# A change to a kernel

A Trainium2 kernel in raw Bass for eight cores. Each change is traced through the code before it is run; then its result is given, and at the end why.

## The inputs

From the reference program:

~~~python
D_MODEL = 1024
BATCH = 4
SEQ = 4096
DEPTH = 1
GRID_W = 64
HEAD_DIM = 64
N_NA_HEADS = D_MODEL // 128
NA_WIDTH = N_NA_HEADS * HEAD_DIM
WIN_H = 8
WIN_W = 16
N_FOURIER_GROUPS = 4
FOURIER_WIDTH = D_MODEL // 2
FOURIER_GROUP_DIM = FOURIER_WIDTH // N_FOURIER_GROUPS
IN_WIDTH = 3 * NA_WIDTH + FOURIER_WIDTH + 2 * D_MODEL
D_FF = 4 * D_MODEL
N_MOD = 6
EPS = 1e-6
def setup_inputs(seed: int = 0) -> dict:
    key = jax.random.key(seed)
    ks = jax.random.split(key, 18)
    f32 = jnp.float32
    def nrm(k, shape, fan_in):
        return jax.random.normal(k, shape, f32) * (fan_in ** -0.5)
    L = DEPTH
    return {
        "x": jax.random.normal(ks[0], (BATCH, SEQ, D_MODEL), f32),
        "c": jax.random.normal(ks[1], (BATCH, D_MODEL), f32),
        "norm1_w": 1.0 + 0.05 * jax.random.normal(ks[2], (L, D_MODEL), f32),
        "norm2_w": 1.0 + 0.05 * jax.random.normal(ks[3], (L, D_MODEL), f32),
        "w_ada": nrm(ks[4], (L, D_MODEL, N_MOD * D_MODEL), D_MODEL) * 0.5,
        "b_ada": 0.02 * jax.random.normal(ks[5], (L, N_MOD * D_MODEL), f32),
        "w_in": nrm(ks[6], (L, D_MODEL, IN_WIDTH), D_MODEL),
        "b_in": 0.02 * jax.random.normal(ks[7], (L, IN_WIDTH), f32),
        "q_norm_w": 1.0 + 0.05 * jax.random.normal(ks[8], (L, HEAD_DIM), f32),
        "k_norm_w": 1.0 + 0.05 * jax.random.normal(ks[9], (L, HEAD_DIM), f32),
        "rpb": 0.1 * jax.random.normal(ks[10], (L, N_NA_HEADS, 2 * WIN_H - 1, 2 * WIN_W - 1), f32),
        "w_na_out": nrm(ks[11], (L, NA_WIDTH, D_MODEL), NA_WIDTH),
        "w_fn_out": nrm(ks[12], (L, FOURIER_WIDTH, D_MODEL), FOURIER_WIDTH),
        "b_fn_out": 0.02 * jax.random.normal(ks[13], (L, D_MODEL), f32),
        "w_o": nrm(ks[14], (L, D_MODEL, D_MODEL), D_MODEL),
        "w_mlp_in": nrm(ks[15], (L, D_MODEL, D_FF), D_MODEL),
        "w_mlp_out": nrm(ks[16], (L, D_FF, D_MODEL), D_FF),
    }
~~~

## The kernel

This version passes the check below. Parts that the changes do not touch are left out, as marked.

~~~python
import contextlib
import numpy as np
import ml_dtypes
import concourse.bass as bass
import concourse.mybir as mybir
from concourse.bass_utils import run_bass_kernel_spmd
F32 = mybir.dt.float32
BF16 = mybir.dt.bfloat16
AF = mybir.ActivationFunctionType
ALU = mybir.AluOpType
AX = mybir.AxisListType
EPS = 1e-6
KB = 1024
ARENA_BYTES = 206 * KB
NEG = -30000.0
LAG = 2
BT_PARTS = (((0, 1280, 256, 256), (256, 128, 256, 512)), ((0, 1408, 128, 256), (128, 128, 384, 512)))
BT_HEAD = 896
ZORD = [0, 32] + list(range(1, 32))
def phase_a_steps():
    qkv = [(kind, idx) for idx in range(4) for kind in "qkv"]
    fold = [x for i in range(8) for x in (qkv[i], ("w", i))] + [("b", 0)] + qkv[8:]
    last = ["q0", "k0", "v0", "q1", "k1", "v1", "q2", "k2", "m0", "q3", "k3", "v2", "K0", "K1", "V0", "K2", "K3", "m1",
            "V1", "v3"]
    groups = [["q0", "q1", "q2", "k0", "q3", "k1", "v0", "k2", "v1", "k3", "v2", "v3"],
              [kind + str(idx) for kind, idx in fold], [kind + str(idx) for kind, idx in qkv], last]
    order = [(g, name) for g, names in enumerate(groups) for name in names]
    base = [[g for g, _ in order].index(i) for i in range(4)]
    inject = {}
    def put(i, *what):
        inject.setdefault(i, []).append(what)
    cost = {"w": 0.2, "b": 0.2, "K": 0.5, "V": 0.5}
    at = [0]
    for _, name in order:
        at.append(at[-1] + cost.get(name[0], 1))
    def ahead(t):
        return max(1, next(i for i, u in enumerate(at) if u >= min(t, at[-1])))
    halo = next(i for i, (_, name) in enumerate(order) if name == "K0")
    due = [(q, at[base[q // 2]] - 2 - 5 * (1 - q % 2)) for q in range(2, 8)] + [(8, at[halo] - 2), (9, at[-1] - 4.5), (10, at[-1])]
    for q, t in due:
        put(ahead(t - 7.5), "S", 2 * q)
        put(ahead(t - 6.5), "S", 2 * q + 1)
        put(ahead(t - 5), "L", q)
        put(ahead(t - 4.2), "D", q)
        if q <= 8:
            put(ahead(t - 1.5), "B", q, 0)
            put(ahead(t), "B", q, 1)
    for h in range(8):
        put(base[2] - 3 + 3 * h, "E", h)
    steps = [("B", 0, 0), ("B", 0, 1), ("B", 1, 0), ("B", 1, 1)]
    pend, seen, j = {}, set(), 0
    for p in range(len(order) + LAG):
        steps += inject.get(p, [])
        if p < len(order):
            g, name = order[p]
# ... lines 56 to 76 left out
        for t, h, at in ((0, 0, 1), (0, 1, 3), (1, 0, 7), (1, 1, 9)):
            fill[b + at].append(("V", M, t, h, 0))
            fill[b + at + 1].append(("V", M, t, h, 1))
        for t, e, at in ((0, 0, 6), (0, 1, 7), (1, 0, 11), (1, 1, 12)):
# ... lines 81 to 91 left out
def build_program():
    nc = bass.Bass("TRN2", target_bir_lowering=False)
    def din(name, shape, dt=F32):
        return nc.dram_tensor(name, list(shape), dt, kind="ExternalInput").ap()
# ... lines 96 to 111 left out
    out_d = nc.dram_tensor("out", [2048, 1024], F32, kind="ExternalOutput").ap()
    S_d = nc.dram_tensor("scr_rows", [64, 64, 512], BF16, kind="Internal").ap()
    S_v = S_d.rearrange("(k h) n c -> k (h n) c", h=2)
    win_v = win_d.rearrange("(kc p) n -> p kc n", p=128)
    wuT_v = wuT_d.rearrange("(g p) n -> p g n", p=128)
    wada_v = wada_d.rearrange("(kc p) n -> p kc n", p=128)
    wna_v = wna_d.rearrange("(a p) n -> p a n", p=128)
# ... lines 119 to 124 left out
    STEPS = phase_a_steps()
    PROJ = [s for s in STEPS if s[0] == "P"]
    NP = len(PROJ)
    QK = [s for s in PROJ if s[5] >= 0]
    NQ = len(QK)
    KJ = [s[5] for s in QK if s[2] == "k"]
    NK = len(KJ)
    EVP = {s[1]: n + 1 for n, s in enumerate(s for s in PROJ if s[5] < 0)}
    FIRST = {kind: min(s[1] for s in PROJ if s[2] == kind) for kind in "qkvwbm"}
    PM = [s[1] for s in PROJ if s[2] == "m"]
    PWB = max(s[1] for s in PROJ if s[2] in "wb")
    ITEMS = [(lp, h) for lp in range(16) for h in range(8)]
    FILL = filler()
    STEPS16 = [(qt, tb) for qt in range(4) for tb in range(4)]
    BEG, END, EVA, EVD = {}, {}, {}, {}
    def use_ends(key, by_act):
        END[key] = len(END) + 1
        if by_act:
            EVA[key] = len(EVA) + 1
        else:
            EVD[key] = len(EVD) + 1
    for it in range(129):
# ... lines 147 to 158 left out
    AT = {n: key for key, n in BEG.items()}
    es = contextlib.ExitStack()
    with es:
        arena = es.enter_context(nc.sbuf_tensor("arena", [128, ARENA_BYTES // 2], BF16))
        PS_all = es.enter_context(nc.psum_tensor("ps_all", [128, 4096], F32))
        def sem(name):
            return es.enter_context(nc.semaphore(name))
        def V(off, shape, dt):
            n = int(np.prod(shape[1:]))
            esz = 2 if dt == BF16 else 4
            off = int(off)
            assert off % 4 == 0 and off + n * esz <= ARENA_BYTES, (off, shape)
            v = arena[0:shape[0], off // 2:(off + n * esz) // 2]
            if dt == F32:
                v = v.bitcast(F32)
            if len(shape) == 3:
                v = v.rearrange("p (a b) -> p a b", a=shape[1])
            elif len(shape) == 4:
                v = v.rearrange("p (a b c) -> p a b c", a=shape[1], b=shape[2])
            return v
        def bank(k):
            return PS_all[:, k * 512:(k + 1) * 512]
        def pair(k):
            return PS_all[:, k * 1024:(k + 1) * 1024]
        def bank_bf(k):
            return bank(k).bitcast(BF16)
        def bc(ap, shape):
            return ap.to_broadcast(list(shape))
# ... lines 187 to 202 left out
        stat = V(2688, [128, 64], F32)
# ... lines 204 to 208 left out
        wada_buf = [V((14 + i * 8) * KB, [128, 8, 512], BF16) for i in range(4)]
        hT_own = V(14 * KB, [128, 8, 2048], BF16)
        qT = V(46 * KB, [128, 4, 2048], BF16)
        kT = V(62 * KB, [128, 4, 2304], BF16)
        hTh = V(80 * KB, [128, 8, 256], BF16)
        Vaug = V(86 * KB, [128, 18, 8, 65], BF16)
        btab = V(105 * KB, [128, 4, 2 * BT_HEAD], BF16)
        btab_h = V(105 * KB, [128, 8, BT_HEAD], BF16)
        Wqkv = [V((131 + i * 8) * KB, [128, 8, 512], BF16) for i in range(3)]
        xs = [V((155 + i * 2) * KB, [128, 1024], BF16) for i in range(4)]
        Wup = V(163 * KB, [128, 8, 512], BF16)
        wuT = V(171 * KB, [128, 4, 1024], BF16)
        wada2 = V(171 * KB, [128, 8, 512], BF16)
        xin = [V((179 + i * 4) * KB, [128, 1024], F32) for i in range(3)]
        junk = V(191 * KB, [128, 1024], BF16)
        kf = [V(o * KB, [128, 512], F32) for o in (193, 195)]
        rstd = [V((199 + i * 2) * KB, [128, 512], F32) for i in range(2)]
        sq = [V((203 + i) * KB, [128, 512], BF16) for i in range(3)]
        attT = V(46 * KB, [128, 4, 2048], BF16)
        tmpS = [V(119 * KB + i * 2560, [128, 1280], BF16) for i in range(2)]
        Pb = [V(193 * KB + i * 2560, [128, 1280], BF16) for i in range(3)]
        att = [V(202 * KB + i * KB, [128, 8, 64], BF16) for i in range(2)]
        rec = [V(204 * KB + i * 32, [128, 8], F32) for i in range(2)]
        Ops = [bank(b)[:, 0:260].rearrange("p (a b) -> p a b", a=4) for b in (3, 4)]
        hTs = [V((131 + i * 4) * KB, [128, 8, 256], BF16) for i in range(2)]
        Vb = [V((80 + i) * KB, [128, 512], BF16) for i in range(4)]
        X1b = [V((139 + i * 2) * KB, [128, 2, 512], BF16) for i in range(2)]
        XC_OFF = [155 * KB, 155 * KB + 2560, 155 * KB + 5120, 187 * KB, 187 * KB + 2560]
# ... lines 237 to 239 left out
        YT = V(80 * KB, [128, 4, 2048], BF16)
        Zv = YT.rearrange("p g (b c l) -> p c (g b) l", b=4, c=64)
        WgA = [V(o * KB, [128, 8, 256], BF16) for o in (171, 175, 163, 167)]
        WgB = [V(o * KB, [128, 8, 256], BF16) for o in (143, 139, 131, 135)]
        Wna = V(147 * KB, [128, 4, 1024], BF16)
# ... lines 245 to 260 left out
        xs2 = [V(o * KB, [128, 1024], BF16) for o in (128, 78, 203, 6)]
        junk2 = V(4 * KB, [128, 1024], BF16)
        aTq = [V((187 + i * 8) * KB, [128, 8, 512], BF16) for i in range(2)]
        sqf = [V(o * KB, [128, 512], F32) for o in (128, 78)]
        s_cst, s_sm, s_gbc = sem("cst_in"), sem("smalls_in"), sem("gbc_in")
        s_wa, s_sc, s_rep = [sem(f"wada_in{i}") for i in range(4)], sem("silu"), sem("silu_rep")
        s_mod, s_m1, s_vk, s_ak = sem("mod1_mm"), sem("mod1_ready"), sem("dve_own"), sem("act_own")
        s_win = {k: sem(f"w{k}_in") for k in "qrkvw"}
        s_ss, s_lnx = sem("x_ss"), sem("x_ln")
        s_x, s_rst, s_xs = [sem(f"x_in{i}") for i in range(3)], sem("x_rstd"), sem("xs_ready")
        s_tp, s_tpe, s_tpa = sem("tp_done"), sem("hT_ready"), sem("hT_ready_act")
        s_pj, s_pe_ev = sem("proj_done"), sem("proj_out")
        s_sq, s_bn, s_ln, s_rs, s_qk, s_kw = sem("qk_sq"), sem("qk_sum"), sem("qk_ln"), sem("qk_rstd"), sem("qk_normed"), sem("k_weighted")
        s_twb, s_bt, s_bte, s_wa2, s_m2 = sem("twb_in"), [sem(f"btab_in{i}") for i in range(8)], sem("btab_exp"), sem("wada2_in"), sem("mod2_ready")
        s_S, s_S5, s_ex, s_P, s_PV = sem("scores"), sem("scores_fifth"), sem("exp"), sem("probs"), sem("pv")
        s_rec, s_fin = sem("att_rec"), sem("att_norm")
        s_mu, s_mA, s_mD = sem("spare_mm"), sem("spare_act"), sem("spare_dve")
        s_x1w, s_xc, s_zB = [sem("x1_out0"), sem("x1_out1")], [sem(f"xc_in{i}") for i in range(5)], sem("z_lower")
        s_wna, s_wg, s_wf, s_wfn = sem("wna_in"), [sem(f"wg_in{i}") for i in range(4)], [sem("wf_in0"), sem("wf_in1")], sem("wfn_ready")
        s_mg, s_sa, s_sb, s_t1, s_t2, s_m = sem("mg_mm"), sem("sig_a"), sem("sig_b"), sem("mg_t1"), sem("mg_t2"), sem("mT_ready")
        s_so, s_wo = [sem("wo_in0"), sem("wo_in1")], sem("wo_ready")
        s_xr, s_C, s_acc = [sem(f"xr_in{i}") for i in range(4)], sem("wo_mm"), sem("acc_x1")
        s_xs2, s_tp2, s_h2 = sem("xs2_ready"), sem("tp2_done"), sem("h2T_ready")
        s_w1 = [sem("w1_in0"), sem("w1_in1")]
        s_st2, s_w2 = [sem("w2_in0"), sem("w2_in1")], sem("w2_ready")
        s_u, s_sqf, s_a, s_d, s_ac2, s_out = sem("up_mm"), sem("up_sq"), sem("up_act"), sem("down_mm"), sem("acc_add"), sem("out_done")
        def spare_free(e, key):
            n = BEG[key]
            if n >= 3:
                old = AT[n - 3]
                if old in EVA:
                    e.wait_ge(s_mA, EVA[old])
                else:
                    e.wait_ge(s_mD, EVD[old])
        def spare(key):
            return bank(5 + BEG[key] % 3)
        def pos(t, jj):
            return 512 * t + 128 * jj if jj < 4 else 1024 + 128 * t
        def zcols(k1):
            return Zv[:, k1:k1 + 1] if k1 in (0, 32) else Zv[:, k1:65 - k1:64 - 2 * k1]
        def pe_program(e):
            def mod2(out, i):
                if i in (0, 1, 6, 7):
                    for kc in range(8):
                        ins = e.matmul(out, lhsT=screp[:, kc, :], rhs=wada2[:, kc, :], start=(kc == 0), stop=(kc == 7))
                else:
                    for cb in range(4):
                        for kc in range(8):
                            ins = e.matmul(out[:, cb:cb + 1], lhsT=wada2[:, kc, cb * 128:(cb + 1) * 128],
                                           rhs=scb[:, kc:kc + 1], start=(kc == 0), stop=(kc == 7))
                return ins
            def transposes(q, half):
                b = 2 * q + half
                tp = bank_bf(b if b < 4 else 0)
                e.wait_ge(s_xs, 2 * q + 2)
                if b >= 4:
                    e.wait_ge(s_tpe, b - 2)
                for k in range(4):
                    for t in range(2):
                        kc = 4 * half + k
                        ins = e.transpose(out=tp[:, k * 256 + t * 128:k * 256 + (t + 1) * 128],
                                          in_=xs[(2 * q + t) % 4][:, kc * 128:(kc + 1) * 128], identity=ident)
                ins.then_inc(s_tp)
# ... lines 324 to 387 left out
            def scores(i):
                lp, h = ITEMS[2 * i]
                c1, hp, nt = max(lp + 2, 3), h // 2, 4 if lp < 2 else 5
                if i >= 1:
                    e.wait_ge(s_ex, i)
                for u in range(nt):
                    for t in range(2):
                        jj = u if t == 1 or nt == 4 else (u - 1) % 5
                        pr = slice(64 * t, 64 * t + 64)
                        if t == 1 and jj == 4:
                            e.wait_ge(s_S5, i - 7)
                        ins = e.matmul(PS_all[:, pos(t, jj):pos(t, jj) + 128],
                                       lhsT=kT[pr, hp, (c1 - jj) * 128:(c1 - jj + 1) * 128],
                                       rhs=qT[pr, hp, lp * 128:(lp + 1) * 128], start=True, stop=True)
                        if t == 0 and jj == 4:
                            ins.then_inc(s_S5)
                ins.then_inc(s_S)
            def att_tp(lp):
                key = ("att", lp)
                e.wait_ge(s_fin, 2 * lp + 2)
                spare_free(e, key)
                tpa = spare(key).bitcast(BF16)
                attf = att[lp % 2].rearrange("p a b -> p (a b)")
                for hp in range(4):
                    ins = e.transpose(out=tpa[:, hp * 128:(hp + 1) * 128], in_=attf[:, hp * 128:(hp + 1) * 128],
                                      identity=ident)
                ins.then_inc(s_mu)
            def fill(f):
                if f[0] == "T":
                    _, M, half = f
                    e.wait_ge(s_xs, 2 * (9 + M) + 2)
                    spare_free(e, f)
                    tp = spare(f).bitcast(BF16)
                    for k in range(4):
                        for t in range(2):
                            kc = 4 * half + k
                            ins = e.transpose(out=tp[:, k * 256 + t * 128:k * 256 + (t + 1) * 128],
                                              in_=xs[(18 + 2 * M + t) % 4][:, kc * 128:(kc + 1) * 128], identity=ident)
                    ins.then_inc(s_mu)
                elif f[0] == "V":
                    _, M, t, h, part = f
                    key = f[:4]
                    if part == 0:
                        if h == 1 and t == 0:
                            e.wait_ge(s_mD, EVD[("T", M, 1)])
                        spare_free(e, key)
                    for kc in range(4 * part, 4 * part + 4):
                        lhsT = hTs[M % 2][:, kc, t * 128:(t + 1) * 128] if h == 1 else hT_own[:, kc, 2 * M + t::16]
                        ins = e.matmul(spare(key), lhsT=lhsT, rhs=Wup[:, kc, :], start=(kc == 0), stop=(kc == 7))
                    if part == 1:
                        ins.then_inc(s_mu)
                elif f[0] == "X":
                    _, M, t, x = f
                    e.wait_ge(s_mA, EVA[("V", M, t, 1)])
                    spare_free(e, f)
                    e.matmul(spare(f), lhsT=frow[0][x], rhs=Vb[2 * t], start=True, stop=False)
                    e.matmul(spare(f), lhsT=frow[1][x], rhs=Vb[2 * t + 1], start=False, stop=True).then_inc(s_mu)
                elif f[0] == "m":
                    e.wait_ge(s_wa2, 16 * (f[1] + 1))
                    spare_free(e, f)
                    mod2(spare(f), f[1]).then_inc(s_mu)
                elif f[0] == "Z":
                    k1 = f[1]
                    c, sl = k1 % 32 // 2, k1 % 2
                    rows = slice(64 if k1 == 32 else 0, 64 if k1 == 0 else 128)
                    if k1 == 0:
                        e.wait_ge(s_twb, 16)
                    if k1 % 2 == 0:
                        e.wait_ge(s_xc[c % 5], 32 * (c // 5 + 1))
                    spare_free(e, f)
                    for g in range(4):
                        gs = slice(g * 128, (g + 1) * 128)
                        zo = spare(f).rearrange("p (t g l) -> p g t l", t=4, g=4)[:, g]
                        ins = e.matmul(zo, lhsT=Xc[c % 5][rows, sl, gs], rhs=Tc[c % 5][rows, sl, :],
                                       start=True, stop=(k1 != 0))
                        if k1 == 0:
                            ins = e.matmul(zo, lhsT=brow[64:65, gs], rhs=twb[64:65, :], start=False, stop=True)
                    ins.then_inc(s_mu)
            e.wait_ge(s_qk, NQ)
            e.wait_ge(s_kw, NK)
            e.wait_ge(s_pe_ev, len(EVP))
            scores(0)
            for it, (lp, h) in enumerate(ITEMS):
                if it % 2 == 0 and it + 2 < 128:
                    scores(it // 2 + 1)
                for f in FILL[it]:
                    fill(f)
                e.wait_ge(s_P, it // 2 + 1)
                if h % 4 == 0 and lp >= 1:
                    e.wait_ge(s_fin, 2 * (lp - 1) + h // 4 + 1)
                c1, nt = max(lp + 2, 3), 4 if lp < 2 else 5
                for jj in range(nt):
                    ins = e.matmul(Ops[h // 4][:, h % 4, :], lhsT=Pb[it // 2 % 3][:, pos(it % 2, jj):pos(it % 2, jj) + 128],
                                   rhs=Vaug[:, c1 - jj, h, :], start=(jj == 0), stop=(jj == nt - 1))
                ins.then_inc(s_PV)
                if h == 3 and lp > 0:
                    att_tp(lp - 1)
            att_tp(15)
            for f in FILL[128]:
                fill(f)
            e.wait_ge(s_ex, 64)
            e.wait_ge(s_wna, 16)
            e.wait_ge(s_wfn, 8)
            e.wait_ge(s_mD, len(EVD))
            for it in range(32):
                oc, tb = it // 4, it % 4
                kb = 4 * (it % 2)
                cols = slice(tb * 512, (tb + 1) * 512)
                oA = slice(oc * 128, (oc + 1) * 128)
                oG = slice((oc % 2) * 128, (oc % 2 + 1) * 128)
                if it % 8 == 0:
                    e.wait_ge(s_wg[it // 8], 32)
                if it >= 2:
                    e.wait_ge(s_t2, it - 1)
                for kc in range(8):
                    e.matmul(bank(kb), lhsT=WgA[oc // 2][:, kc, oG], rhs=hT_own[:, kc, cols], start=(kc == 0), stop=(kc == 7))
                for kc in range(8):
                    e.matmul(bank(kb + 1), lhsT=WgB[oc // 2][:, kc, oG], rhs=hT_own[:, kc, cols], start=(kc == 0),
                             stop=(kc == 7))
                for hp in range(4):
                    e.matmul(bank(kb + 2), lhsT=Wna[:, hp, oA], rhs=attT[:, hp, cols], start=(hp == 0),
                             stop=(hp == 3))
                for gq in range(4):
                    ins = e.matmul(bank(kb + 3), lhsT=Wfn[:, gq, oA], rhs=YT[:, gq, cols], start=(gq == 0),
                                   stop=(gq == 3))
                ins.then_inc(s_mg)
            def tp2(q):
                e.wait_ge(s_xs2, 2 * q + 2)
                for half in range(2):
                    b = 2 * q + half
                    if b >= 2:
                        e.wait_ge(s_h2, b - 1)
                    for k in range(4):
                        for t in range(2):
                            kc = 4 * half + k
                            ins = e.transpose(out=bank_bf(4 + half)[:, k * 256 + t * 128:k * 256 + (t + 1) * 128],
                                              in_=xs2[(2 * q + t) % 4][:, kc * 128:(kc + 1) * 128], identity=ident)
                    ins.then_inc(s_tp2)
            e.wait_ge(s_t2, 31)
            e.wait_ge(s_wo, 8)
            for g in range(16):
# ... lines 529 to 538 left out
                if g == 3:
                    e.wait_ge(s_t2, 32)
                if g >= 3 and g % 2 == 1:
                    tp2((g - 3) // 2)
            def up(i):
# ... lines 544 to 546 left out
                if qt == 0:
                    e.wait_ge(s_h2, 4 * tb + 4)
                for fc in range(8):
                    n = 8 * i + fc
# ... lines 551 to 575 left out
            for i in range(16):
                if i + 1 < 16:
                    up(i + 1)
                if i == 0:
                    e.wait_ge(s_h2, 16)
                down(i)
        def act_program(e):
            own = 0
            def square(n):
                e.wait_ge(s_x[n % 3], 16 * (n // 3 + 1))
                e.activation(out=junk, in_=xin[n % 3], func=AF.Square, accum_out=stat[:, n:n + 1]).then_inc(s_ss)
            def rnorm(q):
                st = stat[:, 2 * q:2 * q + 2]
                e.wait_ge(s_ss, 2 * q + 2)
                e.activation(out=st, in_=st, func=AF.Ln, scale=1.0, bias=eps1k).then_inc(s_lnx)
                e.wait_ge(s_lnx, q + 1)
                e.activation(out=st, in_=st, func=AF.Exp, scale=-0.5).then_inc(s_rst)
            e.wait_ge(s_sm, 16)
            e.activation(out=sc_sb, in_=c_sb, func=AF.Silu).then_inc(s_sc)
            e.wait_ge(s_vk, 1)
            for q in range(2):
                for n in (2 * q, 2 * q + 1):
                    if n >= 1:
                        e.wait_ge(s_ss, n)
                    square(n)
                rnorm(q)
# ... lines 602 to 608 left out
            for s in STEPS:
                if s[0] == "S":
                    e.wait_ge(s_ss, s[1])
                    square(s[1])
                elif s[0] == "L":
# ... lines 614 to 623 left out
                elif s[0] == "Q":
# ... lines 625 to 628 left out
                    if j >= 2:
                        e.wait_ge(s_qk, j - 1)
                    e.activation(out=rs, in_=bank(7)[:, 0:n], func=AF.Ln, scale=1.0, bias=eps64).then_inc(s_ln)
                    e.wait_ge(s_ln, j + 1)
                    e.activation(out=rs, in_=rs, func=AF.Exp, scale=-0.5).then_inc(s_rs)
                elif s[0] == "E":
                    h = s[1]
                    e.wait_ge(s_bt[h], 16)
                    e.activation(out=btab_h[:, h, :], in_=btab_h[:, h, :], func=AF.Exp).then_inc(s_bte)
            def exp(i):
                nk = 1024 if i < 8 else 1280
                e.wait_ge(s_S, i + 1)
                if i >= 2:
                    e.wait_ge(s_P, i - 1)
                e.activation(out=tmpS[i % 2][:, 0:nk], in_=PS_all[:, 0:nk], func=AF.Exp).then_inc(s_ex)
            def fill(f):
                if f[0] == "S":
                    e.wait_ge(s_ss, f[1])
                    square(f[1])
                elif f[0] == "L":
                    rnorm(f[1])
                elif f[0] == "V" and f[4] == 1:
                    _, M, t, h, _ = f
                    e.wait_ge(s_mu, END[f[:4]])
                    if M >= 1:
                        e.wait_ge(s_mu, END[("X", M - 1, t, 1)])
                    e.activation(out=Vb[2 * t + h], in_=spare(f[:4]), func=AF.Copy).then_inc(s_mA)
                elif f[0] == "X" and f[3] == 1:
                    _, M, t, _ = f
                    e.wait_ge(s_mu, END[f])
                    if M >= 1:
                        e.wait_ge(s_x1w[t], 32 * M)
                    e.activation(out=X1b[t][:, 1, :], in_=spare(f), func=AF.Copy).then_inc(s_mA)
                elif f[0] == "Z":
                    k1 = f[1]
                    w = 1 if k1 in (0, 32) else 2
                    zin = spare(f).rearrange("p (b s g l) -> p b s g l", b=2, s=2, l=8)
                    e.wait_ge(s_mu, END[f])
                    if k1 == 0:
                        e.wait_ge(s_PV, 96)
                    e.activation(out=zcols(k1)[64:128], in_=zin[64:128, 1, 0:w], func=AF.Copy).then_inc(s_zB)
            e.wait_ge(s_qk, NQ)
            exp(0)
# ... lines 672 to 678 left out
            for it in range(32):
                oc, kb, st = it // 4, 4 * (it % 2), it % 2
                e.wait_ge(s_mg, it + 1)
                if it >= 2:
                    e.wait_ge(s_t2, it - 1)
                e.activation(out=sa[st], in_=bank(kb), func=AF.Sigmoid, bias=bin_pp[:, 16 + oc:17 + oc],
                             scale=1.0).then_inc(s_sa)
# ... lines 686 to 688 left out
            for g in range(16):
                st = stat[:, 40 + g:41 + g]
                e.wait_ge(s_acc, g + 1)
                e.activation(out=junk2, in_=acc[g], func=AF.Square, accum_out=st).then_inc(s_ak)
                own += 1
                e.wait_ge(s_ak, own)
                e.activation(out=st, in_=st, func=AF.Ln, scale=1.0, bias=eps1k).then_inc(s_ak)
                own += 1
                e.wait_ge(s_ak, own)
                e.activation(out=st, in_=st, func=AF.Exp, scale=-0.5).then_inc(s_ak)
                own += 1
                e.wait_ge(s_ak, own)
                if g >= 4:
                    e.wait_ge(s_tp2, 2 * ((g - 4) // 2) + 2)
                e.activation(out=xs2[g % 4], in_=acc[g], func=AF.Copy, scale=st).then_inc(s_xs2)
            for n in range(128):
                e.wait_ge(s_u, n + 1)
                if n >= 2:
                    e.wait_ge(s_a, n - 1)
                e.activation(out=sqf[n % 2], in_=bank(n % 4), func=AF.Square).then_inc(s_sqf)
        def dve_program(e):
            own = 0
# ... lines 711 to 715 left out
            e.tensor_scalar(out=n1w32, in0=n1w, scalar1=32.0, scalar2=None, op0=ALU.mult)
            e.tensor_scalar(out=n2w32, in0=n2w, scalar1=32.0, scalar2=None, op0=ALU.mult)
            e.tensor_copy(out=bu_bf, in_=bin_pp[:, 12:16]).then_inc(s_vk)
            own += 1
            e.wait_ge(s_sc, 1)
            e.tensor_copy(out=scb, in_=sc_sb)
            e.tensor_copy(out=screp, in_=bc(sc_sb.unsqueeze(2), [128, 8, 128])).then_inc(s_rep)
            def scale_x(q):
                e.wait_ge(s_rst, q + 1)
                if q >= 11:
                    e.wait_ge(s_mu, END[("T", q - 11, 1)])
                elif q >= 2:
                    e.wait_ge(s_tp, 2 * (q - 2) + 2)
                for n in (2 * q, 2 * q + 1):
                    e.tensor_scalar(out=xs[n % 4], in0=xin[n % 3], scalar1=stat[:, n:n + 1], scalar2=None,
                                    op0=ALU.mult).then_inc(s_xs)
            scale_x(0)
            scale_x(1)
            e.wait_ge(s_mod, 1)
            e.tensor_tensor(out=ppx[:, 0:16], in0=bank(7)[:, 0:16], in1=bada_pp[:, 0:16], op=ALU.add).then_inc(s_vk)
            own += 1
            e.wait_ge(s_vk, own)
            e.scalar_tensor_tensor(out=gs1, in0=ppx[:, 8:16], scalar=1.0, in1=n1w32, op0=ALU.add,
                                   op1=ALU.mult).then_inc(s_m1)
            e.wait_ge(s_m1, 1)
            def mod2(out, i, signal):
                sec, half = (4 + i) // 2, (4 + i) % 2
                if sec in (2, 5):
                    dst = (gate1_bc if sec == 2 else gate2_bc)[:, half * 512:(half + 1) * 512]
                    if i == 0:
                        e.wait_ge(s_gbc, 32)
                    e.tensor_tensor(out=dst, in0=out, in1=dst, op=ALU.add).then_inc(signal)
                else:
                    c0 = (sec - 1) * 8 + half * 4
                    e.tensor_tensor(out=ppx[:, c0:c0 + 4], in0=out[:, 0:4],
                                    in1=bada_pp[:, sec * 8 + half * 4:sec * 8 + half * 4 + 4], op=ALU.add).then_inc(signal)
            for s in STEPS:
# ... lines 753 to 768 left out
                elif s[0] == "P":
# ... lines 770 to 774 left out
                    if kind == "v":
                        e.tensor_copy(out=Vaug[:, 4 * o + idx, :, 0:64],
                                      in_=bank(k).rearrange("p (a b) -> p a b", a=8)).then_inc(s_pe_ev)
                    elif kind == "w":
                        e.tensor_copy(out=Wup[:, idx, :], in_=bank(k)).then_inc(s_pe_ev)
                    elif kind == "b":
                        e.tensor_copy(out=brow[64:65, :], in_=bank(k)[64:65, :]).then_inc(s_pe_ev)
                    else:
                        mod2(bank(k), idx, s_pe_ev)
# ... lines 784 to 798 left out
            def probs(i):
                lp, h = ITEMS[2 * i]
                S, P, tab = tmpS[i % 2], Pb[i % 3], btab[:, h // 2]
                e.wait_ge(s_ex, i + 1)
                if i < 4:
                    e.wait_ge(s_bte, h + 2)
# ... lines 805 to 815 left out
            def att_rec(lp, half):
                hs = slice(half * 4, half * 4 + 4)
                e.wait_ge(s_PV, 8 * lp + 4 * half + 4)
                if lp >= 2:
                    e.wait_ge(s_fin, 2 * lp - 2)
                e.reciprocal(out=rec[lp % 2][:, hs], in_=Ops[half][:, :, 64]).then_inc(s_rec)
            def att_norm(lp, half):
                hs = slice(half * 4, half * 4 + 4)
                e.wait_ge(s_rec, 2 * lp + half + 1)
                if lp >= 2 and half == 0:
                    e.wait_ge(s_mu, END[("att", lp - 2)])
                e.tensor_tensor(out=att[lp % 2][:, hs, :], in0=Ops[half][:, :, 0:64],
                                in1=bc(rec[lp % 2][:, hs].unsqueeze(2), [128, 4, 64]), op=ALU.mult).then_inc(s_fin)
            def att_out(lp):
                key = ("att", lp)
                e.wait_ge(s_mu, END[key])
                e.tensor_tensor(out=attT[:, :, lp * 128:(lp + 1) * 128],
                                in0=spare(key).bitcast(BF16)[:, 0:512].rearrange("p (a b) -> p a b", a=4),
                                in1=bc(bin_pp[:, 8:12].unsqueeze(2), [128, 4, 128]), op=ALU.add).then_inc(s_mD)
            def fill(f):
                if f[0] == "T":
                    _, M, half = f
                    tp = spare(f).bitcast(BF16)
                    e.wait_ge(s_mu, END[f])
                    if half == 0:
                        if M >= 2:
                            e.wait_ge(s_mu, END[("V", M - 2, 1, 1)])
                        else:
                            e.wait_ge(s_pj, NP)
                    for k in range(4):
                        kc = 4 * half + k
                        ins = e.tensor_scalar(out=hTs[M % 2][:, kc, :], in0=tp[:, k * 256:(k + 1) * 256],
                                              scalar1=gs1[:, kc:kc + 1], scalar2=sh1[:, kc:kc + 1], op0=ALU.mult,
                                              op1=ALU.add)
                    ins.then_inc(s_mD)
                elif f[0] == "D":
                    scale_x(f[1])
                elif f[0] == "X" and f[3] == 0:
                    _, M, t, _ = f
                    e.wait_ge(s_mu, END[f])
                    if M >= 1:
                        e.wait_ge(s_x1w[t], 32 * M)
                    e.tensor_copy(out=X1b[t][:, 0, :], in_=spare(f)).then_inc(s_mD)
                elif f[0] == "m":
                    e.wait_ge(s_mu, END[f])
                    mod2(spare(f), f[1], s_mD)
                elif f[0] == "Z":
                    k1 = f[1]
                    w = 1 if k1 in (0, 32) else 2
                    zin = spare(f).rearrange("p (b s g l) -> p b s g l", b=2, s=2, l=8)
                    e.wait_ge(s_zB, ZORD.index(k1) + 1)
                    e.tensor_copy(out=zcols(k1)[0:65], in_=zin[0:65, 0, 0:w]).then_inc(s_mD)
                elif f[0] == "F":
                    r = f[1]
                    e.wait_ge(s_wf[r % 2], 32 * (r // 2 + 1))
                    e.scalar_tensor_tensor(out=Wfn[:, r // 2, (r % 2) * 512:(r % 2 + 1) * 512], in0=stgb[r % 2], scalar=svec,
                                           in1=stga[r % 2], op0=ALU.mult, op1=ALU.add).then_inc(s_wfn)
# ... lines 873 to 897 left out
            for it in range(32):
                oc, kb, st = it // 4, 4 * (it % 2), it % 2
                e.wait_ge(s_sa, it + 1)
                if it >= 2:
                    e.wait_ge(s_m, it - 1)
                e.tensor_tensor(out=t1[st], in0=bank(kb + 2), in1=sa[st], op=ALU.mult).then_inc(s_t1)
                e.wait_ge(s_sb, it + 1)
                e.scalar_tensor_tensor(out=t2[st].rearrange("p (l c) -> p l c", l=8),
                                       in0=bank(kb + 3).rearrange("p (c l) -> p l c", l=8),
                                       scalar=bfn_pp[:, oc:oc + 1], in1=sbg[st].rearrange("p (l c) -> p l c", l=8),
                                       op0=ALU.add, op1=ALU.mult).then_inc(s_t2)
            e.wait_ge(s_m2, 1)
            def h2(q):
                for half in range(2):
                    b = 2 * q + half
                    e.wait_ge(s_tp2, b + 1)
                    for k in range(4):
                        kc = 4 * half + k
                        ins = e.tensor_scalar(out=h2T[:, kc, q * 256:(q + 1) * 256],
                                              in0=bank_bf(4 + half)[:, k * 256:(k + 1) * 256],
                                              scalar1=gs2[:, kc:kc + 1], scalar2=sh2[:, kc:kc + 1], op0=ALU.mult,
                                              op1=ALU.add)
                    ins.then_inc(s_h2)
# ... lines 921 to 926 left out
            def relu2(i):
                if i >= 2:
                    e.wait_ge(s_d, 8 * (i - 1))
                for fc in range(8):
                    n = 8 * i + fc
                    e.wait_ge(s_sqf, n + 1)
                    e.scalar_tensor_tensor(out=aTq[i % 2][:, fc, :], in0=bank(n % 4), scalar=0.0, in1=sqf[n % 2],
                                           op0=ALU.is_gt, op1=ALU.mult).then_inc(s_a)
            relu2(0)
            h2(7)
            for i in range(16):
# ... lines 938 to 940 left out
                for tl in range(4):
                    for half in range(2):
# ... lines 943 to 945 left out
                        if qt >= 1 and tl == 0 and half == 0:
                            e.wait_ge(s_ac2, 8 * (i - 4) + 8)
                        e.tensor_tensor(out=acc[g][:, hc], in0=bank(4 + n % 4), in1=acc[g][:, hc], op=ALU.add).then_inc(s_ac2)
        def pool_program(e):
            for nb in range(4):
                e.dma_start(out=wada_buf[nb], in_=wada_v[:, :, nb * 512:(nb + 1) * 512]).then_inc(s_wa[nb], 16)
            for i in range(2):
                e.dma_start(out=Wqkv[0][:, :, 256 * i:256 * i + 256],
                            in_=win_v[:, :, 256 * i:256 * i + 256]).then_inc(s_win["qr"[i]], 16)
            for i, kind in ((1, "k"), (2, "v")):
                for hf in range(2):
                    ks = slice(4 * hf, 4 * hf + 4)
                    e.dma_start(out=Wqkv[i][:, ks, :], in_=win_v[:, ks, i * 512:(i + 1) * 512]).then_inc(s_win[kind], 16)
            def wada2_in(i):
                e.dma_start(out=wada2, in_=wada_v[:, :, (4 + i) * 512:(5 + i) * 512]).then_inc(s_wa2, 16)
            for s in STEPS:
# ... lines 962 to 977 left out
                        wada2_in(1 + PM.index(p - 1))
                elif s[0] == "Q" and s[1] in KJ:
                    j = s[1]
                    i, (_, p, _, idx, o, _, _) = KJ.index(j), QK[j]
                    n = 512 if o < 4 else 256
                    e.wait_ge(s_qk, j + 1)
                    e.tensor_scalar(out=kT[:, idx, o * 512:o * 512 + n], in0=kf[i % 2][:, 0:n], scalar1=kw8, scalar2=None,
                                    op0=ALU.mult).then_inc(s_kw)
            e.wait_ge(s_pj, NP)
            e.dma_start(out=Wna, in_=wna_v).then_inc(s_wna, 16)
            e.dma_start(out=WgB[0], in_=win_v[:, :, 3072:3328]).then_inc(s_wg[0], 16)
            e.wait_ge(s_qk, NQ)
            e.dma_start(out=twb[64:65, :], in_=twb_d).then_inc(s_twb, 16)
            for i in range(3, 8):
                e.wait_ge(s_mu, END[("m", i - 1)])
                wada2_in(i)
            e.wait_ge(s_mu, END[("m", 7)])
            for i in range(2):
                e.dma_start(out=WgA[i], in_=win_v[:, :, 2048 + 256 * i:2304 + 256 * i]).then_inc(s_wg[i], 16)
            e.wait_ge(s_mu, END[("V", 7, 1, 1)])
            e.wait_ge(s_x1w[0], 32 * 8)
            e.wait_ge(s_x1w[1], 32 * 8)
            e.wait_ge(s_xc[15 % 5], 32 * (15 // 5 + 1))
            for i in range(1, 4):
                if i >= 2:
                    e.dma_start(out=WgA[i], in_=win_v[:, :, 2048 + 256 * i:2304 + 256 * i]).then_inc(s_wg[i], 16)
                e.dma_start(out=WgB[i], in_=win_v[:, :, 3072 + 256 * i:3328 + 256 * i]).then_inc(s_wg[i], 16)
            e.wait_ge(s_PV, 128)
            e.wait_ge(s_mD, len(EVD))
            nwo = 0
            for it in range(32):
                e.wait_ge(s_t1, it + 1)
                e.wait_ge(s_t2, it + 1)
                e.tensor_tensor(out=mT[:, it // 4, (it % 4) * 512:(it % 4 + 1) * 512], in0=t1[it % 2], in1=t2[it % 2],
                                op=ALU.add).then_inc(s_m)
# ... lines 1013 to 1016 left out
            def w1(qt):
                for kc in range(8):
                    e.dma_start(out=W1q[qt % 2][:, kc, :],
                                in_=w1_v[:, kc, qt * 1024:(qt + 1) * 1024]).then_inc(s_w1[qt % 2], 16)
            def w2(qt, fc):
                i = qt * 8 + fc
                e.wait_ge(s_st2[i % 2], 16 * (i // 2 + 1))
                e.tensor_tensor(out=W2q[qt % 2][:, fc, :], in0=stg2[i % 2], in1=gate2_bc, op=ALU.mult).then_inc(s_w2)
# ... lines 1025 to 1033 left out
                w1(qt)
                if qt >= 2:
                    e.wait_ge(s_d, 32 * (qt - 1))
                for fc in range(8):
                    w2(qt, fc)
        def sp_program(e):
            e.dma_start(out=smalls, in_=smalls_d).then_inc(s_sm, 16)
            e.dma_start(out=cst, in_=cst_d).then_inc(s_cst, 16)
            def x_in(n):
                if n >= 3:
                    e.wait_ge(s_xs, n - 2)
                src = x_d[n * 128:(n + 1) * 128, :] if n < 18 else xcol_v[n - 18]
                e.dma_start(out=xin[n % 3], in_=src).then_inc(s_x[n % 3], 16)
            for n in range(18):
                if n == 4:
                    e.wait_ge(s_wa[3], 16)
                x_in(n)
            e.dma_start(out=gate1_bc, in_=bada_d[:, 2048:3072].partition_broadcast(128)).then_inc(s_gbc, 16)
            e.dma_start(out=gate2_bc, in_=bada_d[:, 5120:6144].partition_broadcast(128)).then_inc(s_gbc, 16)
            for n in range(18, 24):
                x_in(n)
            def rows_out(M, t):
                e.wait_ge(s_mD, EVD[("X", M, t, 0)])
                e.wait_ge(s_mA, EVA[("X", M, t, 1)])
                for c in range(2):
                    e.dma_start(out=S_d[:, 2 * M + t + 16 * c::32, :],
                                in_=X1b[t][64 * c:64 * c + 64]).then_inc(s_x1w[t], 16)
            def wfn_in(r):
                if r >= 2:
                    e.wait_ge(s_wfn, r - 1)
                cs = slice((r % 2) * 512, (r % 2 + 1) * 512)
                e.dma_start(out=stga[r % 2], in_=wfna_v[:, r // 2, cs]).then_inc(s_wf[r % 2], 16)
                e.dma_start(out=stgb[r % 2], in_=wfnb_v[:, r // 2, cs]).then_inc(s_wf[r % 2], 16)
            def cols_in(c):
                i = c % 5
                if c >= 5:
                    e.wait_ge(s_mu, END[("Z", 2 * (c - 5) + 1)])
                e.dma_start(out=Xc[i], in_=S_v[2 * c:2 * c + 2].rearrange("k p c -> p k c")).then_inc(s_xc[i], 16)
                e.dma_start(out=Tc[i].rearrange("p a b -> p (a b)"), in_=tw_d[c]).then_inc(s_xc[i], 16)
# ... lines 1073 to 1079 left out
            rows_out(5, 1)
            e.wait_ge(s_xs, 34)
            for r in range(8):
                wfn_in(r)
# ... lines 1084 to 1095 left out
            def w2_in(i):
                if i >= 2:
                    e.wait_ge(s_w2, i - 1)
                e.dma_start(out=stg2[i % 2], in_=w2_v[:, i, :]).then_inc(s_st2[i % 2], 16)
# ... lines 1100 to 1118 left out
            def _(e):
                pe_program(e)
            @block.scalar
            def _(e):
                act_program(e)
            @block.vector
            def _(e):
                dve_program(e)
            @block.gpsimd
            def _(e):
                pool_program(e)
            @block.sync
            def _(e):
                sp_program(e)
    return nc
def _rows(hf):
    return np.arange(64) if hf == 0 else np.arange(63, -1, -1)
def _bias_tables(rpb, hf):
    R = _rows(hf)
# ... lines 1138 to 1156 left out
_DFT_CACHE = {}
def _dft_tables(hf):
    if hf in _DFT_CACHE:
        return _DFT_CACHE[hf]
    R = _rows(hf)
# ... lines 1162 to 1191 left out
def _pp(v, n):
    return np.ascontiguousarray(np.asarray(v, np.float32).reshape(n, 128).T)
_NC_CACHE = {}
def make_in_maps(inputs):
# ... lines 1196 to 1222 left out
    qkw = np.stack([np.tile(f("q_norm_w")[0], 2), np.tile(f("k_norm_w")[0], 2)], axis=1)
    btabs = [_bias_tables(rpb, hf) for hf in range(2)]
    in_maps = []
    for core in range(8):
        b, hf = core // 2, core % 2
        R = _rows(hf)
# ... lines 1229 to 1241 left out
def assemble(results, dtype=np.float32):
    out = np.empty((4, 4096, 1024), dtype)
    for core in range(8):
        b, hf = core // 2, core % 2
        R = _rows(hf)[:32]
        o = np.asarray(results[core]["out"]).reshape(32, 64, 1024)
        out[b].reshape(64, 64, 1024)[R] = o
    return out
def kernel(**inputs):
    if "nc" not in _NC_CACHE:
        _NC_CACHE["nc"] = build_program()
    nc = _NC_CACHE["nc"]
    in_maps = make_in_maps(inputs)
    res = run_bass_kernel_spmd(nc, in_maps, core_ids=list(range(8)))
    return assemble(res.results)
~~~

## The check

Each version is built for the chip and then run in the instruction-level simulator with its race detector on. The run must end, and the outputs must be finite and agree with the reference within bounds. A version can fail by a data race, a semaphore race, a deadlock, NaN or inf, wrong values, a read of memory that it has not written, or a refusal by the build. The simulator fills memory that was never written with NaN and refuses most reads of bytes that still belong to an earlier tile.

## Change 1, to the kernel above

~~~diff
--- before.py
+++ after.py
@@ -36,14 +36,14 @@
     def ahead(t):
         return max(1, next(i for i, u in enumerate(at) if u >= min(t, at[-1])))
     halo = next(i for i, (_, name) in enumerate(order) if name == "K0")
-    due = [(q, at[base[q // 2]] - 2 - 5 * (1 - q % 2)) for q in range(2, 8)] + [(8, at[halo] - 2), (9, at[-1] - 4.5), (10, at[-1])]
+    due = [(q, at[base[q // 2]] - 2 - 5 * (1 - q % 2)) for q in range(2, 8)] + [(8, at[halo] - 2), (9, at[-1] - 7), (10, at[-1] - 1)]
     for q, t in due:
-        put(ahead(t - 7.5), "S", 2 * q)
-        put(ahead(t - 6.5), "S", 2 * q + 1)
-        put(ahead(t - 5), "L", q)
-        put(ahead(t - 4.2), "D", q)
+        put(ahead(t - 8.5), "S", 2 * q)
+        put(ahead(t - 7.5), "S", 2 * q + 1)
+        put(ahead(t - 6.5), "L", q)
+        put(ahead(t - 5.5), "D", q)
         if q <= 8:
-            put(ahead(t - 1.5), "B", q, 0)
+            put(ahead(t - 2.6), "B", q, 0)
             put(ahead(t), "B", q, 1)
     for h in range(8):
         put(base[2] - 3 + 3 * h, "E", h)
@@ -219,7 +219,7 @@
         Wup = V(163 * KB, [128, 8, 512], BF16)
         wuT = V(171 * KB, [128, 4, 1024], BF16)
         wada2 = V(171 * KB, [128, 8, 512], BF16)
-        xin = [V((179 + i * 4) * KB, [128, 1024], F32) for i in range(3)]
+        xin = [V(o * KB, [128, 1024], F32) for o in (179, 183, 187, 124)]
         junk = V(191 * KB, [128, 1024], BF16)
         kf = [V(o * KB, [128, 512], F32) for o in (193, 195)]
         rstd = [V((199 + i * 2) * KB, [128, 512], F32) for i in range(2)]
@@ -267,7 +267,7 @@
         s_mod, s_m1, s_vk, s_ak = sem("mod1_mm"), sem("mod1_ready"), sem("dve_own"), sem("act_own")
         s_win = {k: sem(f"w{k}_in") for k in "qrkvw"}
         s_ss, s_lnx = sem("x_ss"), sem("x_ln")
-        s_x, s_rst, s_xs = [sem(f"x_in{i}") for i in range(3)], sem("x_rstd"), sem("xs_ready")
+        s_x, s_rst, s_xs = [sem(f"x_in{i}") for i in range(4)], sem("x_rstd"), sem("xs_ready")
         s_tp, s_tpe, s_tpa = sem("tp_done"), sem("hT_ready"), sem("hT_ready_act")
         s_pj, s_pe_ev = sem("proj_done"), sem("proj_out")
         s_sq, s_bn, s_ln, s_rs, s_qk, s_kw = sem("qk_sq"), sem("qk_sum"), sem("qk_ln"), sem("qk_rstd"), sem("qk_normed"), sem("k_weighted")
@@ -463,6 +463,18 @@
                         if k1 == 0:
                             ins = e.matmul(zo, lhsT=brow[64:65, gs], rhs=twb[64:65, :], start=False, stop=True)
                     ins.then_inc(s_mu)
+            def gates(it):
+                oc, tb, kb = it // 4, it % 4, 4 * (it % 2)
+                cols = slice(tb * 512, (tb + 1) * 512)
+                oG = slice((oc % 2) * 128, (oc % 2 + 1) * 128)
+                if it % 8 == 0:
+                    e.wait_ge(s_wg[it // 8], 32)
+                if it >= 2:
+                    e.wait_ge(s_t2, it - 1)
+                for g, Wg in enumerate((WgA, WgB)):
+                    for kc in range(8):
+                        e.matmul(bank(kb + g), lhsT=Wg[oc // 2][:, kc, oG], rhs=hT_own[:, kc, cols], start=(kc == 0),
+                                 stop=(kc == 7))
             e.wait_ge(s_qk, NQ)
             e.wait_ge(s_kw, NK)
             e.wait_ge(s_pe_ev, len(EVP))
@@ -472,6 +484,9 @@
                     scores(it // 2 + 1)
                 for f in FILL[it]:
                     fill(f)
+                if it == 126:
+                    e.wait_ge(s_ex, 64)
+                    gates(0)
                 e.wait_ge(s_P, it // 2 + 1)
                 if h % 4 == 0 and lp >= 1:
                     e.wait_ge(s_fin, 2 * (lp - 1) + h // 4 + 1)
@@ -485,7 +500,6 @@
             att_tp(15)
             for f in FILL[128]:
                 fill(f)
-            e.wait_ge(s_ex, 64)
             e.wait_ge(s_wna, 16)
             e.wait_ge(s_wfn, 8)
             e.wait_ge(s_mD, len(EVD))
@@ -494,16 +508,8 @@
                 kb = 4 * (it % 2)
                 cols = slice(tb * 512, (tb + 1) * 512)
                 oA = slice(oc * 128, (oc + 1) * 128)
-                oG = slice((oc % 2) * 128, (oc % 2 + 1) * 128)
-                if it % 8 == 0:
-                    e.wait_ge(s_wg[it // 8], 32)
-                if it >= 2:
-                    e.wait_ge(s_t2, it - 1)
-                for kc in range(8):
-                    e.matmul(bank(kb), lhsT=WgA[oc // 2][:, kc, oG], rhs=hT_own[:, kc, cols], start=(kc == 0), stop=(kc == 7))
-                for kc in range(8):
-                    e.matmul(bank(kb + 1), lhsT=WgB[oc // 2][:, kc, oG], rhs=hT_own[:, kc, cols], start=(kc == 0),
-                             stop=(kc == 7))
+                if it >= 1:
+                    gates(it)
                 for hp in range(4):
                     e.matmul(bank(kb + 2), lhsT=Wna[:, hp, oA], rhs=attT[:, hp, cols], start=(hp == 0),
                              stop=(hp == 3))
@@ -582,8 +588,8 @@
         def act_program(e):
             own = 0
             def square(n):
-                e.wait_ge(s_x[n % 3], 16 * (n // 3 + 1))
-                e.activation(out=junk, in_=xin[n % 3], func=AF.Square, accum_out=stat[:, n:n + 1]).then_inc(s_ss)
+                e.wait_ge(s_x[n % 4], 16 * (n // 4 + 1))
+                e.activation(out=junk, in_=xin[n % 4], func=AF.Square, accum_out=stat[:, n:n + 1]).then_inc(s_ss)
             def rnorm(q):
                 st = stat[:, 2 * q:2 * q + 2]
                 e.wait_ge(s_ss, 2 * q + 2)
@@ -727,7 +733,7 @@
                 elif q >= 2:
                     e.wait_ge(s_tp, 2 * (q - 2) + 2)
                 for n in (2 * q, 2 * q + 1):
-                    e.tensor_scalar(out=xs[n % 4], in0=xin[n % 3], scalar1=stat[:, n:n + 1], scalar2=None,
+                    e.tensor_scalar(out=xs[n % 4], in0=xin[n % 4], scalar1=stat[:, n:n + 1], scalar2=None,
                                     op0=ALU.mult).then_inc(s_xs)
             scale_x(0)
             scale_x(1)
@@ -984,14 +990,14 @@
                     e.tensor_scalar(out=kT[:, idx, o * 512:o * 512 + n], in0=kf[i % 2][:, 0:n], scalar1=kw8, scalar2=None,
                                     op0=ALU.mult).then_inc(s_kw)
             e.wait_ge(s_pj, NP)
-            e.dma_start(out=Wna, in_=wna_v).then_inc(s_wna, 16)
-            e.dma_start(out=WgB[0], in_=win_v[:, :, 3072:3328]).then_inc(s_wg[0], 16)
             e.wait_ge(s_qk, NQ)
             e.dma_start(out=twb[64:65, :], in_=twb_d).then_inc(s_twb, 16)
             for i in range(3, 8):
                 e.wait_ge(s_mu, END[("m", i - 1)])
                 wada2_in(i)
             e.wait_ge(s_mu, END[("m", 7)])
+            e.dma_start(out=WgB[0], in_=win_v[:, :, 3072:3328]).then_inc(s_wg[0], 16)
+            e.dma_start(out=Wna, in_=wna_v).then_inc(s_wna, 16)
             for i in range(2):
                 e.dma_start(out=WgA[i], in_=win_v[:, :, 2048 + 256 * i:2304 + 256 * i]).then_inc(s_wg[i], 16)
             e.wait_ge(s_mu, END[("V", 7, 1, 1)])
@@ -1040,10 +1046,10 @@
             e.dma_start(out=smalls, in_=smalls_d).then_inc(s_sm, 16)
             e.dma_start(out=cst, in_=cst_d).then_inc(s_cst, 16)
             def x_in(n):
-                if n >= 3:
-                    e.wait_ge(s_xs, n - 2)
+                if n >= 4:
+                    e.wait_ge(s_xs, n - 3)
                 src = x_d[n * 128:(n + 1) * 128, :] if n < 18 else xcol_v[n - 18]
-                e.dma_start(out=xin[n % 3], in_=src).then_inc(s_x[n % 3], 16)
+                e.dma_start(out=xin[n % 4], in_=src).then_inc(s_x[n % 4], 16)
             for n in range(18):
                 if n == 4:
                     e.wait_ge(s_wa[3], 16)
~~~

### Trace

1. The diff, hunk by hunk.
- `due` and the `put` offsets: q=9 moves to `at[-1] - 7`, q=10 to `at[-1] - 1`. S, L, D and the first B move earlier.
- `xin`: a fourth buffer at 124 KB; the others stay at 179, 183 and 187 KB.
- `s_x`: four semaphores.
- `gates(it)`: new helper holding the two gate matmul groups, banks kb and kb+1, with the `s_wg` and `s_t2` waits.
- At `it == 126`: wait `s_ex` 64, then `gates(0)`. The `s_ex` wait after FILL[128] goes, and the merge loop calls `gates(it)` for it >= 1.
- `square` and `scale_x`: `n % 3` becomes `n % 4`.
- Pool: the `WgB[0]` and `Wna` loads move behind the m7 wait.
- `x_in`: waits `s_xs` n-3 and uses slot n%4.

2. Fourth `xin` buffer, space. `btab` is 4*1792*2 = 14336 bytes, 105 to 119 KB. `tmpS` is two of 2560 bytes, 119 to 124 KB. `xin[3]` takes 124 to 128 KB, and `xs2[0]` and `sqf[0]` start at 128 KB. No printed view overlaps it; lines 187 to 260 are partly left out, so an unseen view there cannot be excluded.

3. `xin` rotation. Slot n%4 previously held tile n-4. That tile is finished when `s_xs` reaches n-3, which is what `e.wait_ge(s_xs, n - 3)` asks. The ACT read is covered too, because `scale_x` waits `s_rst`, which follows the squares. Counts: n=4 waits `s_xs` 1, n=17 waits 14, n=33 waits 30. The reader waits 16*(n//4+1) on `s_x[n%4]`: n=3 gives 16, n=18 gives 80 on slot 2 (tiles 2, 6, 10, 14, 18, five loads). Each slot has one load in flight, so the Trainium skill's warning about two DMAs sharing one semaphore is not met.

4. `gates(0)` at it=126. Does it overwrite scores still being read? The last `scores` call is at it=124 (`it + 2 < 128`), for i=63, in columns 0 to 1279 (banks 0 to 2). `s_ex` 64 means exp(63) has finished reading them. PV at 126 and 127 writes bank 4, and spares are banks 5 to 7. Banks 0 and 1 are therefore free, and bank 2 is covered by the same wait, earlier in PE order than the merge loop's it=0.

5. Can the `s_ex` 64 wait block? exp(63) needs `s_S` 64, from it=124, and `s_P` 62, from probs(61). The Pb slot for i=61 was last used by i=58, long past. The ACT attention loop is left out, but the printed waits need nothing PE issues after 126.

6. `gates(0)` waits `s_wg[0]` 32: `WgB[0]` plus `WgA[0]`. Both now sit behind END[("m", 7)], so m7 must be in FILL[126] or earlier. The part of `filler` that places m7 is left out. The Pool queue keeps `s_pj` NP ahead of the moved loads, so the Wqkv bytes at 143 to 155 KB stay guarded. The removed PE waits on `s_wg` and `s_t2` reappear inside `gates` with the same values.

7. The schedule, with numbers. Group 0 is 12 entries of cost 1, so at[12] = 12. Group 1 is eight of 1.2, one of 0.2 and four of 1, or 13.8, so base[2]=33 and at[33]=25.8. Group 2 adds 12, giving at[45]=37.8. Group 3 before "K0" has 12 entries of cost 1 (m0 costs the default 1), so halo is index 57 and at[57]=49.8. From K0 on: K0, K1, V0, K2, K3 at 0.5 each make 2.5, m1 adds 1, V1 adds 0.5, v3 adds 1. The sum is 5.0, and at[-1] = 54.8.

8. Early trips. q=2: t=5, so S4, S5, L2, D2 all land at p=1, in that order within the list. q=3: t=10, S6 at 2, S7 at 3, L at 4, D at 5. D3 waits `s_tp` 4, given by the initial B(1,1). q=4: t=18.8, S8 at 10.3, after the S7 position; D4 at 13.3, after B(2,1) at 5. q=7: t=35.8, S14 at 27.3. All in rising n.

9. q=8 and q=9. q=8: t = 49.8 - 2 = 47.8. q=9: t = 54.8 - 7 = 47.8. Do both tiles then land on the same steps? `put(ahead(t - 8.5), "S", 2 * q)` looks up 39.3; at[46]=38.8 and at[47]=39.8, so p=47 for both. `put(ahead(t - 7.5), ...)` looks up 40.3, giving p=48 for both. Rounding cannot split them, as no `at` value is near 39.3 or 40.3.

10. `put` appends in loop order, so inject[47] contains ("S",16) then ("S",18), and inject[48] ("S",17) then ("S",19). `steps += inject.get(p, [])` keeps that order. Before the change q=9 had t=50.3, putting S18 at 42.8 and S17 at 41.3, so the order was rising.

11. ACT on that order. The branch is `e.wait_ge(s_ss, s[1])` followed by `square(s[1])`, and each square adds 1 to `s_ss`. Squares 0 to 15 leave 16. S16 waits 16, passes, and leaves 17. S18 then waits `s_ss` 18. The only printed producer is `square`, on ACT, and the next one, S17, stands behind this wait in ACT's own program. `s_ss` stays at 17.

12. Could anything else raise it? `then_inc(s_ss)` appears only in `square`; `rnorm` raises `s_lnx` and `s_rst`. Part of `phase_a_steps` and of ACT's start is left out, but the printed append fixes the order and the printed waits assume one increment per tile. The Trainium skill describes each engine as having its own instruction stream and synchronizing through semaphores, so no other engine skips this wait for ACT.

13. Consequence. ACT never runs L8, so `s_rst` stays at 8 and DVE blocks in scale_x(8). PE then blocks on `s_xs` 18 or on a missing ACT result, and Pool and SP follow.

14. Weighing. The buffer rotation, the bank reuse and the moved loads hold in the printed lines, with m7's place and hidden views at 124 KB open. The wait at S18 is unmeetable on every schedule and comes in phase A, before `gates`. The forecast is a deadlock.

Verdict before the run: it deadlocks (chance of passing: 4 in 100).

### Result

The version deadlocked.

~~~text
DeadlockException: Deadlock detected!
simulate(): machine quiescent with 5 timeline(s) still parked — deadlock:
  Core 0: ACT waits for an instruction of its own.
  Core 0: ACT is stuck at I-7430 (EventSemaphore, just before kernel.py:592): x_ss (Sem118) is 17 and must be >= 18. ACT I-7432 (Activation, kernel.py:592) would add 1, but comes 2 instructions after this wait, on the same engine; 16 more instructions would add to it.
  Core 0: SP is stuck at I-10788 (EventSemaphore, just before kernel.py:1052): xs_ready (Sem125) is 16 and must be >= 17. DVE I-8885 (TensorScalarPtr, kernel.py:736) would add 1, but comes 7 instructions after I-8878, where DVE is stuck; 17 more instructions would add to it.
  Core 0: PE is stuck at I-820 (EventSemaphore, just before kernel.py:386): qk_ln (Sem133) is 24 and must be >= 25. ACT I-7435 (Activation, kernel.py:637) would add 1, but comes 5 instructions after I-7430, where ACT is stuck; 11 more instructions would add to it.
  Core 0: PL is stuck at I-10481 (EventSemaphore, just before kernel.py:990): qk_normed (Sem135) is 24 and must be >= 26. DVE I-8879 (TensorScalarPtr, kernel.py:803) would add 1, but comes 1 instruction after I-8878, where DVE is stuck; 11 more instructions would add to it.
  Core 0: DVE is stuck at I-8878 (EventSemaphore, just before kernel.py:803): qk_rstd (Sem134) is 24 and must be >= 25. ACT I-7437 (Activation, kernel.py:639) would add 1, but comes 7 instructions after I-7430, where ACT is stuck; 11 more instructions would add to it.
~~~

## Trying a fix

Steps 9 to 11 found this fault. The message's ACT wait, x_ss 17 of 18, is S18's; the activation two instructions later is S17, which would supply the missing count. The repair must place S18 after S17, so only the due time of q=9 changes.

~~~diff
--- before.py
+++ after.py
@@ -37,5 +37,5 @@
         return max(1, next(i for i, u in enumerate(at) if u >= min(t, at[-1])))
     halo = next(i for i, (_, name) in enumerate(order) if name == "K0")
-    due = [(q, at[base[q // 2]] - 2 - 5 * (1 - q % 2)) for q in range(2, 8)] + [(8, at[halo] - 2), (9, at[-1] - 7), (10, at[-1] - 1)]
+    due = [(q, at[base[q // 2]] - 2 - 5 * (1 - q % 2)) for q in range(2, 8)] + [(8, at[halo] - 2), (9, at[-1] - 5), (10, at[-1] - 1)]
     for q, t in due:
         put(ahead(t - 8.5), "S", 2 * q)
~~~

With q=9 due at 49.8, S18, S19, L9 and D9 fall at 49, 50, 51 and 52. S16, S17, L8 and D8 stay at 47 to 50, and S20 follows at 53, so squares and norms rise. D10 at 56 still follows B(8,1). No space total changes. The remaining risks, which the deadlock could have hidden, are a left-out view at 124 KB and the place of m7 before gates(0). They are modest. Chance of passing: 84 in 100.

The patched version passed the check.

The pass confirms that the new order of squares ends the deadlock, with the moved buffers, gates and loads in place; the patched version was not run on a chip. The patch cures the fault and adds no wait. It gives up two units of the lead asked for q=9, whose steps still look up earlier times than before the change. The printed due times show no other q pair to mend. One sentence before the run was wrong: the activation two instructions after the stuck wait is S18's own square, since `square(18)` waits on `s_x` and then runs the activation. S17, which would supply the missing count, comes later, at the next injection point.

## Why change 1 failed

Each square waits for a count equal to its own index, and each adds one, so ACT must meet the squares in rising n. Before the change the due times 47.8 and 50.3 kept q=8 and q=9 apart.

The rule is in the code. The Trainium skill (its page on debugging hangs) lists an unsatisfiable set of semaphore waits as a cause of hangs, and ScalarE's queue is strict FIFO, so a chip would hang too (not run).

The trace in hindsight. The forecast was right, and by the right cause. Steps 9 to 11 decided it. Step 11 slips only in calling S17 the next producer: S18's own square comes first behind the wait, and S17 follows it. Both stand behind the wait, so the conclusion holds.

Step 13 is false in "DVE blocks in scale_x(8)". The message has DVE waiting for qk_rstd, 24 against 25, ahead of that call. `s_rst` staying at 8 agrees with the code.

The doubts of steps 2 and 6 rested on left-out lines: hidden views at 124 KB and the place of m7. The patched version leaves both alone, ran to the end and passed, which settles them for the simulator. Step 12 also rested partly on unseen lines of `phase_a_steps` and ACT, and the message confirms it.

To carry over. When due times of several injected groups are shifted and each step waits for a count equal to its own index, recompute every lookup and merge the groups into one list per engine. Check that the indices still rise, above all where two groups fall on the same time.
